# A change to a kernel

A Trainium2 kernel in Tile. Each change is traced through the code before it is run; then its result is given, and at the end why.

## The reference

~~~python
import jax, jax.numpy as jnp
from jax import lax
import numpy as np
D_MODEL = 1024
BATCH = 1
SEQ = 1024
DEPTH = 1
N_META = 16
GLA_HEADS = 4
GLA_DK = D_MODEL // 2
GLA_DV = D_MODEL
GLA_DKH = GLA_DK // GLA_HEADS
GLA_DVH = GLA_DV // GLA_HEADS
GLA_RANK = 16
GATE_TAU = 16.0
CHUNK = 64
META_PAD = CHUNK - N_META
CONF_CH = D_MODEL
CONF_K = 31
D_FF = 2816
FFN_K = 3
IN_WIDTHS = (GLA_DK, GLA_DK, GLA_DV, GLA_DV, GLA_RANK, 2 * CONF_CH, D_MODEL, D_MODEL)
N_IN = sum(IN_WIDTHS)
RMS_EPS = 1e-6
LN_EPS = 1e-5
kernel_name = "gla_conformer_gated_hybrid_block"
def split_points(widths):
    pts, acc = [], 0
    for w in widths[:-1]:
        acc += w
        pts.append(acc)
    return pts
def rms_norm(x, g):
    xf = x.astype(jnp.float32)
    y = xf * lax.rsqrt(jnp.mean(xf * xf, axis=-1, keepdims=True) + RMS_EPS)
    return (y * g.astype(jnp.float32)).astype(x.dtype)
def layer_norm(x, g, b):
    xf = x.astype(jnp.float32)
    mu = jnp.mean(xf, axis=-1, keepdims=True)
    var = jnp.mean(jnp.square(xf - mu), axis=-1, keepdims=True)
    y = (xf - mu) * lax.rsqrt(var + LN_EPS)
    return (y * g.astype(jnp.float32) + b.astype(jnp.float32)).astype(x.dtype)
def causal_dwconv(x, w, b):
    K, C = w.shape
    out = lax.conv_general_dilated(
        x, w[:, None, :].astype(x.dtype), window_strides=(1,), padding=[(K - 1, 0)],
        dimension_numbers=("NWC", "WIO", "NWC"), feature_group_count=C)
    return out + b.astype(x.dtype)
def gla_chunked(q, k, v, log_a):
    out_dtype = v.dtype
    q, k, v, log_a = (t.astype(jnp.float32) for t in (q, k, v, log_a))
    B, H, T, dk = q.shape
    dv = v.shape[-1]
    n = T // CHUNK
    def to_chunks(t):
        return jnp.moveaxis(t.reshape(B, H, n, CHUNK, t.shape[-1]), 2, 0)
    qc, kc, vc, ac = (to_chunks(t) for t in (q, k, v, log_a))
    mask = jnp.tril(jnp.ones((CHUNK, CHUNK), dtype=bool))[:, :, None]
    def step(S, inp):
        qi, ki, vi, ai = inp
        b = jnp.cumsum(ai, axis=-2)
        b_last = b[..., -1:, :]
        o_inter = jnp.einsum('bhck,bhkv->bhcv', qi * jnp.exp(b), S)
        diff = b[..., :, None, :] - b[..., None, :, :]
        decay = jnp.where(mask, jnp.exp(jnp.where(mask, diff, 0.0)), 0.0)
        scores = jnp.einsum('bhik,bhjk,bhijk->bhij', qi, ki, decay)
        o = o_inter + jnp.einsum('bhij,bhjv->bhiv', scores, vi)
        S_new = S * jnp.exp(b_last)[..., 0, :, None] + jnp.einsum(
            'bhck,bhcv->bhkv', ki * jnp.exp(b_last - b), vi)
        return S_new, o
    S0 = jnp.zeros((B, H, dk, dv), jnp.float32)
    _, oc = lax.scan(step, S0, (qc, kc, vc, ac))
    return jnp.moveaxis(oc, 0, 2).reshape(B, H, T, dv).astype(out_dtype)
def setup_inputs(seed: int = 0) -> dict:
    key = jax.random.key(seed)
    ks = jax.random.split(key, 24)
    nrm = lambda k, shape, s: jax.random.normal(k, shape, jnp.float32) * s
    return {
        "x": nrm(ks[0], (BATCH, SEQ, D_MODEL), 1.0),
        "meta_tokens": nrm(ks[1], (N_META, D_MODEL), 1.0),
        "norm_mix_g": 1.0 + nrm(ks[2], (DEPTH, D_MODEL), 0.02),
        "w_in": nrm(ks[3], (DEPTH, D_MODEL, N_IN), D_MODEL ** -0.5),
        "w_alpha_up": nrm(ks[4], (DEPTH, GLA_RANK, GLA_DK), GLA_RANK ** -0.5),
        "b_alpha": nrm(ks[5], (DEPTH, GLA_DK), 0.1),
        "gla_norm_g": 1.0 + nrm(ks[6], (DEPTH, GLA_DV), 0.02),
        "w_gla_o": nrm(ks[7], (DEPTH, GLA_DV, D_MODEL), GLA_DV ** -0.5),
        "conf_dw_w": nrm(ks[8], (DEPTH, CONF_K, CONF_CH), CONF_K ** -0.5),
        "conf_dw_b": nrm(ks[9], (DEPTH, CONF_CH), 0.02),
        "conf_ln_g": 1.0 + nrm(ks[10], (DEPTH, CONF_CH), 0.02),
        "conf_ln_b": nrm(ks[11], (DEPTH, CONF_CH), 0.02),
        "w_conf_o": nrm(ks[12], (DEPTH, CONF_CH, D_MODEL), CONF_CH ** -0.5),
        "w_out": nrm(ks[13], (DEPTH, D_MODEL, D_MODEL), D_MODEL ** -0.5),
        "norm_ffn_g": 1.0 + nrm(ks[14], (DEPTH, D_MODEL), 0.02),
        "w_up": nrm(ks[15], (DEPTH, D_MODEL, 2 * D_FF), D_MODEL ** -0.5),
        "ffn_dw_w": nrm(ks[16], (DEPTH, FFN_K, D_FF), FFN_K ** -0.5),
        "ffn_dw_b": nrm(ks[17], (DEPTH, D_FF), 0.02),
        "w_down": nrm(ks[18], (DEPTH, D_FF, D_MODEL), D_FF ** -0.5),
        "final_norm_g": 1.0 + nrm(ks[19], (D_MODEL,), 0.02),
    }
def reference(x, meta_tokens, norm_mix_g, w_in, w_alpha_up, b_alpha, gla_norm_g, w_gla_o,
              conf_dw_w, conf_dw_b, conf_ln_g, conf_ln_b, w_conf_o, w_out, norm_ffn_g,
              w_up, ffn_dw_w, ffn_dw_b, w_down, final_norm_g):
    B, S, D = x.shape
    L = S + N_META
    meta = jnp.broadcast_to(meta_tokens[None].astype(x.dtype), (B, N_META, D))
    h = jnp.concatenate([meta, x], axis=1)
    pts = split_points(IN_WIDTHS)
    seq_pad = [(0, 0), (0, 0), (META_PAD, 0), (0, 0)]
    def heads(t):
        return t.reshape(B, L, GLA_HEADS, -1).transpose(0, 2, 1, 3)
    for l in range(DEPTH):
        u = rms_norm(h, norm_mix_g[l])
        proj = u @ w_in[l]
        q, k, v, r, a_lr, c_in, g_gla, g_conf = jnp.split(proj, pts, axis=-1)
        log_a = jax.nn.log_sigmoid(
            (a_lr @ w_alpha_up[l] + b_alpha[l]).astype(jnp.float32)) / GATE_TAU
        qh = jnp.pad(heads(q) * (GLA_DKH ** -0.5), seq_pad)
        kh = jnp.pad(heads(k), seq_pad)
        vh = jnp.pad(heads(v), seq_pad)
        ah = jnp.pad(heads(log_a), seq_pad)
        o = gla_chunked(qh, kh, vh, ah)[:, :, META_PAD:]
        o = rms_norm(o.transpose(0, 2, 1, 3), gla_norm_g[l].reshape(GLA_HEADS, GLA_DVH))
        o = o.reshape(B, L, GLA_DV) * jax.nn.silu(r)
        br_gla = o @ w_gla_o[l]
        c1, c2 = jnp.split(c_in, 2, axis=-1)
        c = c1 * jax.nn.sigmoid(c2)
        c = causal_dwconv(c, conf_dw_w[l], conf_dw_b[l])
        c = layer_norm(c, conf_ln_g[l], conf_ln_b[l])
        br_conf = jax.nn.silu(c) @ w_conf_o[l]
        merged = jax.nn.sigmoid(g_gla) * br_gla + jax.nn.sigmoid(g_conf) * br_conf
        h = h + merged @ w_out[l]
        u = rms_norm(h, norm_ffn_g[l])
        a, bv = jnp.split(u @ w_up[l], 2, axis=-1)
        a = causal_dwconv(a, ffn_dw_w[l], ffn_dw_b[l])
        h = h + (jax.nn.silu(a) * bv) @ w_down[l]
    h = rms_norm(h, final_norm_g)
    return h[:, N_META:]
_drawn_inputs = setup_inputs
def setup_inputs(seed=0):
    import zlib
    import numpy as np
    out = dict(_drawn_inputs(seed))
    spreads = {}
    factors = {'norm_mix_g': 3.497,
     'b_alpha': 3.729,
     'gla_norm_g': 8.0,
     'conf_dw_b': 19.407,
     'conf_ln_g': 59.064,
     'conf_ln_b': 64.0,
     'norm_ffn_g': 12.124,
     'ffn_dw_b': 16.78,
     'final_norm_g': 8.046}
    for name, (base, spread) in spreads.items():
        noise = np.random.default_rng([zlib.crc32(name.encode()), seed]).standard_normal(out[name].shape)
        drawn = base * np.exp(spread * noise) if base else spread * noise
        out[name] = __import__('jax').numpy.asarray(drawn.astype(out[name].dtype))
    for name, factor in factors.items():
        out[name] = (out[name] * factor).astype(out[name].dtype)
    return out
~~~

## The kernel

This version passes the check below. Parts that the changes do not touch are left out, as marked.

~~~python
from collections import deque
from contextlib import ExitStack
import numpy as np
import concourse.bass as bass
import concourse.tile as tile
from concourse import mybir
from concourse.masks import make_identity
F32 = mybir.dt.float32
F32R = mybir.dt.float32r
U8 = mybir.dt.uint8
AF = mybir.ActivationFunctionType
ALU = mybir.AluOpType
P = 128
D = 1024
KT = D // P
SEQ = 1024
META = 16
L = SEQ + META
T0 = META - 2
LQ = L - T0
HEADS = 4
DVH = 256
CH = 128
NCH = SEQ // CH
TAU = 16.0
CONV_K = 31
DFF = 2816
FT = DFF // P
G = 2
RMS_EPS = 1e-6
LN_EPS = 1e-5
NSLOT = 34
SLOT = 1040
HA = 520
QA = HA // 2
CHUNKS_A = [(i * QA, QA) for i in range(4)]
CHUNKS_L = [(0, 348), (348, 346), (694, 346)]
HT = 516
QT = HT // 2
HEADS_UP = 4
HEADS_A = 4
CHUNKS_H = [(0, QT), (QT, QT), (HT, QT), (HT + QT, LQ - HT - QT)]
CHUNKS_Q = [(0, 342), (342, 342), (684, 342)]
BANDS = [64, 32, 16]
FINE = [8, 4, 2, 1]
PV = {}
_o = 0
for _n, _w in [("mix_g", KT), ("b_alpha", HEADS), ("gla_g", KT), ("dw_w", KT * CONV_K), ("dw_b", KT),
               ("ln_g", KT), ("ln_b", KT), ("ffn_g", KT), ("fdw_w", FT * 3), ("fdw_b", FT), ("fin_g", KT)]:
    PV[_n] = _o
    _o += _w
NPV = _o
def level_masks():
    m = np.zeros((P, len(FINE), CH), np.float32)
    j, i = np.arange(P)[:, None], np.arange(P)[None, :]
    for n, s in enumerate(FINE):
        m[:, n] = (j // (2 * s) == i // (2 * s)) & (j % (2 * s) < s) & (i % (2 * s) >= s)
    return m.reshape(P, -1)
def build(ctx, tc, xT, w_mix, w_o3, w_up, w_dn, w_au, pvec, masks, outT):
    nc = tc.nc
    V, S, PO, PE = nc.vector, nc.scalar, nc.gpsimd, nc.tensor
    cst = ctx.enter_context(tc.tile_pool(name="cst", bufs=1))
    slots = ctx.enter_context(tc.tile_pool(name="slots", bufs=NSLOT))
    wraw = ctx.enter_context(tc.tile_pool(name="wraw", bufs=3))
    wspl = ctx.enter_context(tc.tile_pool(name="wspl", bufs=4))
    sm = ctx.enter_context(tc.tile_pool(name="sm", bufs=2))
    uid = [0]
    banks = {}
    def open_banks(**pools):
        if "stack" in banks:
            banks["stack"].close()
            banks.clear()
        banks["stack"] = ExitStack()
        for name, (bufs, width) in pools.items():
            uid[0] += 1
            pool = tc.tile_pool(name=f"{name}_{uid[0]}", bufs=bufs, space=bass.MemoryType.PSUM)
            banks[name] = (banks["stack"].enter_context(pool), width)
    dr = ctx.enter_context(tc.tile_pool(name="dr", bufs=1, space=bass.MemoryType.DRAM))
    def slot(dt=F32, nm="s"):
        uid[0] += 1
        return slots.tile([P, SLOT], dt, tag="slot", name=f"{nm}_{uid[0]}")
    def bank(name):
        uid[0] += 1
        pool, width = banks[name]
        return pool.tile([P, width], F32, tag=name, name=f"{name}_{uid[0]}")
    def psum():
        return bank("prod")[:, :512] if "prod" in banks else bank("mm")
    def psumg():
        return bank("prod")[:, :512] if "prod" in banks else bank("g")
    open_banks(mm=(4, 512), g=(4, 512))
    def small(shape, tag, dt=F32, bufs=None):
        uid[0] += 1
        return sm.tile(shape, dt, tag=tag, name=f"{tag}_{uid[0]}", bufs=bufs)
    def tmp512():
        return small([P, HA], "t512", bufs=5)
    pv = cst.tile([P, NPV], F32, name="pv")
    ones = cst.tile([P, P], F32, name="ones")
    V.memset(ones, 1.0 / D)
    ident = cst.tile([P, P], F32, name="ident")
    make_identity(nc, ident)
    msk = cst.tile([P, len(FINE) * CH], U8, name="msk")
    Pt = cst.tile([P, SEQ], F32, name="Pt")
    PO.memset(Pt, 0.0)
    wau = cst.tile([P, 512], F32R, name="wau")
    nhalf = cst.tile([P, NCH + 1], F32, name="nhalf")
    V.memset(nhalf, -0.5)
    nba = cst.tile([P, HEADS], F32, name="nba")
    def pcol(name, i):
        return pv[:, PV[name] + i : PV[name] + i + 1]
    epsr = cst.tile([P, 1], F32, name="epsr")
    V.memset(epsr, RMS_EPS)
    epsl = cst.tile([P, 1], F32, name="epsl")
    V.memset(epsl, LN_EPS)
    def exp_ln_tables():
        tc.keep_in_program_order(S.preload_act_table_set("natural_log_exp_and_others"))
    def load_alpha(src):
        with tc.high_priority(offset=10000):
            raw = wraw.tile([P, 1024], F32, tag="raw", name="wr_a")
            hl = wspl.tile([P, 1024], F32R, tag="hi", name="wh_a")
            nc.sync.dma_start(raw, src)
            S.activation(hl, raw, AF.Copy)
            lo, full = (t.rearrange("p (k n) -> p k n", n=P)[:, :, 96:112] for t in (hl, raw))
            V.tensor_tensor(lo, full, lo.bitcast(F32), op=ALU.subtract)
        return hl, None
    def pin(ins):
        if rate["pinned"]:
            tc.keep_in_program_order(ins)
    def load_raw(src):
        uid[0] += 1
        raw = wraw.tile([P, 1024], F32, tag="raw", name=f"wr_{uid[0]}")[:, : src.shape[-1]]
        nc.sync.dma_start(raw, src)
        return raw
    def weight_pair(n):
        uid[0] += 1
        hi = wspl.tile([P, 1024], F32R, tag="hi", name=f"wh_{uid[0]}")[:, :n]
        lo = wspl.tile([P, 1024], F32R, tag="lo", name=f"wl_{uid[0]}")[:, :n]
        return hi, lo
    def split_w(raw, eng=None):
        hi, lo = weight_pair(raw.shape[-1])
        pin(S.activation(hi, raw, AF.Copy))
        (eng or V).tensor_tensor(lo, raw, hi.bitcast(F32), op=ALU.subtract)
        return hi, lo
    def split_from(src, raw):
        hi, lo = weight_pair(raw.shape[-1])
        pin(S.activation(lo, raw, AF.Copy, scale=-1.0))
        pin(S.activation(hi, raw, AF.Copy))
        nc.gpsimd.dma_start(lo, src, accum_op=ALU.add)
        return hi, lo
    def load_w(src, by_dma=False, ahead=4000):
        with tc.high_priority(offset=ahead):
            raw = load_raw(src)
            return split_from(src, raw) if by_dma else split_w(raw)
    def mm3(out, whi, wlo, pairs, cols, first=True, last=True):
        n = len(pairs)
        c0, c1 = cols
        if wlo is None:
            for k, (wk, (hi, lo)) in enumerate(pairs):
                PE.matmul(out, whi[:, wk], hi[:, c0:c1], start=first and k == 0, stop=False)
                PE.matmul(out, whi[:, wk], lo[:, c0:c1], start=False, stop=last and k == n - 1)
            return
        for k, (wk, (hi, lo)) in enumerate(pairs):
            PE.matmul(out, whi[:, wk], hi[:, c0:c1], start=first and k == 0, stop=False)
            PE.matmul(out, whi[:, wk], lo[:, c0:c1], start=False, stop=False)
            PE.matmul(out, wlo[:, wk], hi[:, c0:c1], start=False, stop=last and k == n - 1)
    def operand(t, n=2 * HT, eng=None):
        hi, lo = slot(F32R, "oph"), slot(F32R, "opl")
        split(t[:, :n], hi[:, :n], lo[:, :n], eng)
        return hi, lo
    def block(w, act, chunks, off, evac, mid=None):
        whi, wlo = w
        if mid:
            pts = [psum()[:, :n] for _, n in chunks]
            for k in range(KT):
                for (c0, n), pt in zip(chunks, pts):
                    mm3(pt, whi, wlo, [(slice(k * P, (k + 1) * P), act[k])], (off + c0, off + c0 + n), k == 0, k == KT - 1)
            rate["pinned"] = True
            mid()
            for (c0, n), pt in zip(chunks, pts):
                pin(evac(pt, c0, n))
            rate["pinned"] = False
            return
        pairs = [(slice(k * P, (k + 1) * P), act[k]) for k in range(KT)]
        for c0, n in chunks:
            pt = psum()
            mm3(pt[:, :n], whi, wlo, pairs, (off + c0, off + c0 + n))
            evac(pt[:, :n], c0, n)
            tick()
    def ublocks(items):
        ws = [next_w() for _ in items]
        for c0, n in CHUNKS_A:
            for (whi, wlo), (off, evac) in zip(ws, items):
                s0 = max(c0, off)
                m = c0 + n - s0
                pt = psum()[:, :m]
                for k in range(KT):
                    a0 = (k % 2) * HA + s0 % HA
                    mm3(pt, whi, wlo, [(slice(k * P, (k + 1) * P), uop[c0 // HA][k // 2])], (a0, a0 + m),
                        k == 0, k == KT - 1)
                evac(pt, s0 - off, m)
    def split(src, hi, lo, eng=None):
        pin(S.activation(hi, src, AF.Copy))
        (eng or V).tensor_tensor(lo, src, hi.bitcast(F32), op=ALU.subtract)
    def rsqrt_from(pt, out, n, eps, tmp):
        ms, a, _ = tmp
        V.tensor_scalar(ms, pt, eps, None, op0=ALU.add)
        S.activation(a, ms, AF.Ln)
        S.activation(a, a, AF.Exp, scale=-0.5)
        V.tensor_tensor(out, a, a, op=ALU.mult)
        V.scalar_tensor_tensor(out, out, -0.5, ms, op0=ALU.mult, op1=ALU.mult)
        V.scalar_tensor_tensor(out, out, 1.5, a, op0=ALU.add, op1=ALU.mult)
    def chunk_tmps(n):
        return [tmp512()[:, :n] for i in range(2)] + [None]
    conv_q, gla_q, ln_q = deque(), deque(), deque()
    rate = {"conv": 0.0, "gla": 0.0, "ln": 0.0, "conv_due": 0.0, "gla_due": 0.0, "ln_due": 0.0, "ahead": 10000, "pinned": False}
    active = []
    def step(q):
        if q is gla_q:
            if not active:
                active.append(q.popleft())
            done = next(active[0], None)
            if done is None:
                active.pop(0)
            else:
                active.append(active.pop(0))
                if done == 2 and q:
                    active.append(q.popleft())
            return
        while q:
            if next(q[0], None) is not None:
                return
            q.popleft()
    def pending(q):
        return q or (q is gla_q and active)
    def tick():
        for name, q in (("gla", gla_q), ("conv", conv_q), ("ln", ln_q)):
            rate[name + "_due"] = min(rate[name + "_due"] + rate[name], 64.0) if pending(q) else 0.0
            while rate[name + "_due"] >= 1.0 and pending(q):
                step(q)
                rate[name + "_due"] -= 1.0
    def drain(q):
        while pending(q):
            step(q)
    def pair(t, h):
        return t[:, : 2 * h].rearrange("p (e t) -> p e t", t=h)
    exp_ln_tables()
    xs = [[slot(nm="x") for _ in range(KT // 2)] for _ in range(2)]
    uop = [[(slot(F32R, "uh"), slot(F32R, "ul")) for _ in range(KT // 2)] for _ in range(2)]
    for ci, (c0, n) in enumerate(CHUNKS_A):
        hf, t0 = c0 // HA, c0 % HA
        with tc.high_priority(offset=(20000, 9500, 9250, 9000)[ci]):
            for k in range(KT):
                nc.sync.dma_start(pair(xs[hf][k // 2], HA)[:, k % 2, t0 : t0 + n], xT[k, :, c0 : c0 + n])
        if ci == 0:
            nc.scalar.dma_start(pv, pvec)
    for c0, n in CHUNKS_A:
        hf, t0 = c0 // HA, c0 % HA
        pt = psumg()
        for j in range(KT // 2):
            xa, xb = (pair(xs[hf][j], HA)[:, e, t0 : t0 + n] for e in range(2))
            sa, sb = tmp512(), tmp512()
            S.activation(sa[:, :n], xa, AF.Square)
            if c0:
                S.activation(sb[:, :n], xb, AF.Square)
            else:
                V.tensor_tensor(sb[:, :n], xb, xb, op=ALU.mult)
            V.tensor_tensor(sa[:, :n], sa[:, :n], sb[:, :n], op=ALU.add)
            PE.matmul(pt[:, :n], ones, sa[:, :n], start=(j == 0), stop=(j == KT // 2 - 1))
        rs = tmp512()
        rsqrt_from(pt[:, :n], rs[:, :n], n, RMS_EPS, chunk_tmps(n))
        for k in range(KT):
            xc = pair(xs[hf][k // 2], HA)[:, k % 2, t0 : t0 + n]
            V.scalar_tensor_tensor(xc, xc, pcol("mix_g", k), rs[:, :n], op0=ALU.mult, op1=ALU.mult)
            hi, lo = (pair(t, HA)[:, k % 2, t0 : t0 + n] for t in uop[hf][k // 2])
            split(xc, hi, lo, PO if k % 2 else V)
    NB_A, NB_Q, NB_K, NB_V, NB_R, NB_C1, NB_C2, NB_G, NB_H = 0, 1, 5, 9, 17, 25, 33, 41, 49
    seq = [w_mix[i] for i in (NB_A, NB_Q, NB_K)]
    w_alpha = seq[0]
    seq += [w_o3[8 + i] for i in range(8)] + [w_o3[i] for i in range(8)]
    seq += [w_o3[16 + i] for _ in range(2) for i in range(8)]
    wq = deque()
    wpos = [0]
    def prefetch(n):
        while wpos[0] < len(seq) and len(wq) < n:
            src = seq[wpos[0]]
            wq.append(load_alpha(src) if src is w_alpha else load_w(src, wpos[0] < 3, rate["ahead"]))
            wpos[0] += 1
    def next_w(ahead=1):
        prefetch(ahead + 1)
        return wq.popleft()
    def spool(nm, n, count=KT, dt=F32):
        return [dr.tile([P, n], dt, name=f"{nm}_d{i}") for i in range(count)]
    y_d, ys_d, og_d, gg_d, gc_d, sr_d, br_d = (spool(nm, LQ) for nm in ("y", "ys", "og", "gg", "gc", "sr", "br"))
    c_d, v_d = spool("c", L), spool("v", L)
    q_d, k_d = spool("q", LQ, HEADS), spool("k", L, HEADS)
    a_d = spool("a", L, 1, F32R)[0]
    ysum_d = spool("ysum", LQ, 1)[0]
    a_sb = slot(F32R, "a")
    def ev_a(pt, c0, n):
        sl = slice(c0, c0 + n)
        S.activation(a_sb[:, sl], pt, AF.Copy)
        V.tensor_tensor(a_sb[32:48, sl], pt[32:48], a_sb[32:48, sl].bitcast(F32), op=ALU.subtract)
    def copy_ev(dst, scale=1.0):
        return lambda pt, c0, n: S.activation(dst[:, c0 : c0 + n], pt, AF.Copy, scale=scale)
    q, k = slot(nm="q"), slot(nm="k")
    ublocks([(0, ev_a), (T0, copy_ev(q, float(P) ** -0.5)), (0, copy_ev(k))])
    nc.gpsimd.dma_start(a_d, a_sb[:, :L])
    nc.sync.dma_start(q_d[0], q[:, :LQ])
    nc.sync.dma_start(k_d[0], k[:, :L])
    rate["pinned"] = True
    wraw_a = slot(nm="wau")
    nc.sync.dma_start(wraw_a[:, :512], w_au)
    pin(S.activation(wau, wraw_a[:, :512], AF.Copy))
    V.tensor_tensor(wau[64:80, :], wraw_a[64:80, :512], wau[64:80, :].bitcast(F32), op=ALU.subtract)
    mraw = slot(nm="mraw")
    nc.sync.dma_start(mraw[:, : len(FINE) * CH], masks)
    pin(V.tensor_copy(msk, mraw[:, : len(FINE) * CH]))
    V.tensor_scalar(nba, pv[:, PV["b_alpha"] : PV["b_alpha"] + HEADS], -1.0, None, op0=ALU.mult)
    rate["pinned"] = False
    def log_alpha(h):
        a_sb = slot(F32R, "a")
        nc.gpsimd.dma_start(a_sb[:, :L], a_d)
        r = slot(nm="r")
        l = slot(nm="l")
        nb = slot(nm="nb")
        for c0, n in CHUNKS_L:
            pt = psumg()
            PE.matmul(pt[:, :n], wau[:, h * P : (h + 1) * P], a_sb[:, c0 : c0 + n], start=True, stop=True)
            S.activation(r[:, c0 : c0 + n], pt[:, :n], AF.Relu, bias=nba[:, h : h + 1], scale=-1.0)
            S.activation(l[:, c0 : c0 + n], pt[:, :n], AF.Abs, bias=pcol("b_alpha", h))
        S.activation(l[:, :L], l[:, :L], AF.Exp, scale=-1.0)
        S.activation(l[:, :L], l[:, :L], AF.Ln, bias=1.0)
        for c0, n in [(0, META)] + [(META + i * CH, CH) for i in range(NCH)]:
            V.tensor_tensor_scan(nb[:, c0 : c0 + n], r[:, c0 : c0 + n], l[:, c0 : c0 + n], initial=0.0,
                                 op0=ALU.add, op1=ALU.add)
        return nb
    def conv(i):
        c = slot(nm="c")
        nc.sync.dma_start(c[:, :L], c_d[i])
        yield 1
        y = slot(nm="y")
        taps = [META] + [j for j in range(CONV_K) if j != META]
        for j in taps:
            o = max(META - j, 0)
            src, dst, wcol = c[:, j + o - META : j - META + LQ], y[:, o:LQ], pcol("dw_w", i * CONV_K + j)
            if j == META:
                V.tensor_scalar(dst, src, wcol, pcol("dw_b", i), op0=ALU.mult, op1=ALU.add)
            else:
                V.scalar_tensor_tensor(dst, src, wcol, dst, op0=ALU.mult, op1=ALU.add)
            yield 1
        nc.sync.dma_start(y_d[i], y[:, :LQ])
        nc.gpsimd.dma_start(ysum_d, y[:, :LQ], **({"accum_op": ALU.add} if i else {}))
        yield 1
    def gla(h):
        q, k = reload(q_d[h], "q"), reload(k_d[h], "k")
        nb = log_alpha(h)
        yield 1
        vt = [reload(v_d[2 * h + d], "vT") for d in range(2)]
        yield 1
        kx = k[:, META : META + SEQ]
        qx = q[:, 1 : 1 + SEQ]
        nx = nb[:, META : META + SEQ]
        np_ = nb[:, META - 1 : META - 1 + SEQ]
        vtok = [slot(nm="vt"), slot(nm="vt")]
        vmeta = small([16, DVH], "vmeta", bufs=1)
        pt = psumg()
        for d in range(2):
            PE.transpose(pt[:16, d * P : (d + 1) * P], vt[d][:, :META], ident)
        S.activation(vmeta, pt[:16, :DVH], AF.Copy)
        for c2 in range(4):
            pt = psumg()
            for e in range(2):
                for d in range(2):
                    t0 = META + (2 * c2 + e) * CH
                    PE.transpose(pt[:, e * DVH + d * P : e * DVH + (d + 1) * P], vt[d][:, t0 : t0 + CH], ident)
            S.activation(vtok[c2 // 2][:, (c2 % 2) * 512 : (c2 % 2) * 512 + 512], pt, AF.Copy)
            yield 1
        def vc(c):
            return vtok[c // 4][:, (c % 4) * DVH : (c % 4 + 1) * DVH]
        nx3 = nx.rearrange("p (c t) -> p c t", t=CH)
        dec = small([P, NCH], "dec")
        S.activation(dec, nx3[:, :, CH - 1 : CH].rearrange("p c t -> p (c t)"), AF.Exp, scale=-1.0 / TAU)
        kd = slot(nm="kd")
        kd3 = kd[:, :SEQ].rearrange("p (c t) -> p c t", t=CH)
        V.tensor_tensor(kd3, nx3[:, :, CH - 1 : CH].broadcast_to([P, NCH, CH]), nx3, op=ALU.subtract)
        S.activation(kd[:, :SEQ], kd[:, :SEQ], AF.Exp, scale=-1.0 / TAU)
        V.tensor_tensor(kd[:, :SEQ], kd[:, :SEQ], kx, op=ALU.mult)
        km = small([P, 32], "km", bufs=1)
# ... lines 388 to 396 left out
        def level(s):
# ... lines 398 to 401 left out
            E = slot(nm="E")
# ... lines 403 to 427 left out
        def right(t, s):
            return t.rearrange("p (b t) -> p b t", t=2 * s)[:, :, s : 2 * s]
        def fine(n, s, lt, rt):
            pt = psumg()
            half = CH // 2
            for c in range(NCH):
                sl = slice(c * CH, (c + 1) * CH)
                PE.matmul(pt[:, c * half : (c + 1) * half].rearrange("p (b t) -> p b t", t=s), lt[:, sl],
                          right(rt[:, sl], s), start=True, stop=True)
            mk = right(msk[:, n * CH : (n + 1) * CH], s).rearrange("p (o b) t -> p o b t", o=1)
            V.copy_predicated(
                Pc.rearrange("p c (b t) -> p c b t", t=2 * s)[:, :, :, s : 2 * s],
                mk.broadcast_to([P, NCH, half // s, s]),
                pt.rearrange("p (c b t) -> p c b t", t=s, b=half // s))
# ... lines 442 to 488 left out
        sr = [reload(sr_d[2 * h + d], "sr") for d in range(2)]
# ... lines 490 to 492 left out
        def advance(c):
            kv_ps = psumg()
            PE.matmul(kv_ps[:, :DVH], kdT[:, c * CH : (c + 1) * CH], vc(c), start=True, stop=True)
            st2 = small([P, DVH], "st", bufs=4)
            V.scalar_tensor_tensor(st2, sts[-1], dec[:, c : c + 1], kv_ps[:, :DVH], op0=ALU.mult, op1=ALU.add)
            sts.append(st2)
        def output(c):
            op = psumg()
            PE.matmul(op[:, :DVH], qd[:, c * CH : (c + 1) * CH], sts[c], start=True, stop=False)
            PE.matmul(op[:, :DVH], Pt[:, c * CH : (c + 1) * CH], vc(c), start=False, stop=True)
            oc = o[c // 4][:, (c % 4) * DVH : (c % 4 + 1) * DVH]
            S.activation(oc, op[:, :DVH], AF.Copy)
            junk = tmp512()[:, :DVH]
            S.activation(junk, op[:, :DVH], AF.Square, accum_out=ss[:, c : c + 1])
# ... lines 507 to 542 left out
    def layer_norm():
        m, ysum = slot(nm="mean"), reload(ysum_d, "ysum")
        for _ in range(16):
            yield 1
        for c0, n in CHUNKS_Q:
# ... lines 548 to 552 left out
        for i in range(KT):
            y = reload(y_d[i], "yr")
            V.tensor_tensor(y[:, :LQ], y[:, :LQ], m[:, :LQ], op=ALU.subtract)
            nc.sync.dma_start(y_d[i], y[:, :LQ])
            S.activation(y[:, :LQ], y[:, :LQ], AF.Square)
            if i:
                V.tensor_tensor(total[:, :LQ], total[:, :LQ], y[:, :LQ], op=ALU.add)
            else:
                V.tensor_copy(total[:, :LQ], y[:, :LQ])
            yield 1
        exp_ln_tables()
        for c0, n in CHUNKS_Q:
            pt = psumg()
            PE.matmul(pt[:, :n], ones, total[:, c0 : c0 + n], start=True, stop=True)
            rsqrt_from(pt[:, :n], m[:, c0 : c0 + n], n, LN_EPS, chunk_tmps(n))
            yield 1
        for i in range(KT):
            y = reload(y_d[i], "yr")
            V.tensor_tensor(y[:, :LQ], y[:, :LQ], m[:, :LQ], op=ALU.mult)
            S.activation(y[:, :LQ], y[:, :LQ], AF.Silu, bias=pcol("ln_b", i), scale=pcol("ln_g", i))
            nc.sync.dma_start(ys_d[i], y[:, :LQ])
            yield 1
    def reload(src, nm):
        t = slot(nm=nm)
        nc.sync.dma_start(t[:, : src.shape[-1]], src)
        return t
    def unit_weights(src1, src2, ahead, full, by_dma):
        with tc.high_priority(offset=ahead):
            r1, r2 = load_raw(src1), load_raw(src2)
            w1 = None
            if full:
                w1 = split_from(src1, r1) if by_dma else split_w(r1)
            a11, a12, a21, a22 = r1[:, :512], r1[:, 512:], r2[:, :512], r2[:, 512:]
            s1, s2 = Pt[:, 512:], Pt[:, :512]
            PO.tensor_tensor(s1, a21, a22, op=ALU.add)
            PO.tensor_tensor(s2, s1, a11, op=ALU.subtract)
            PO.tensor_tensor(a11, a11, a21, op=ALU.subtract)
            PO.tensor_tensor(a12, a12, s2, op=ALU.subtract)
            if by_dma:
                w21 = split_w(Pt, PO)
                w34 = split_from(r1, r1)
                return w1, w21, w34, split_from(src2[:, 512:], a22)
            if full:
                w21, w34 = split_w(Pt), split_w(r1, PO)
            else:
                w34, w21 = split_w(r1), split_w(Pt)
            return w1, w21, w34, split_w(a22)
    def product(w, c0, op, h, onto=None, more=False):
        pt = bank("prod") if onto is None else onto
        whi, wlo = w
        for q in range(2):
            out = pt[:, q * 512 : q * 512 + h // 2]
            for k in range(4):
                hi, lo = op[k // 2]
                a0 = (k % 2) * h + q * h // 2
                wk = slice(c0 + k * P, c0 + (k + 1) * P)
                for x, y, n in ((whi, hi, 0), (whi, lo, 1), (wlo, hi, 2)):
                    PE.matmul(out, x[:, wk], y[:, a0 : a0 + h // 2], start=onto is None and k == n == 0,
                              stop=k == 3 and n == 2, skip_group_check=more or onto is not None)
        tick()
        return pt
    def unit_parts(h):
        def sums(pt):
            return pt.rearrange("p (q t) -> p q t", t=512)[:, :, : h // 2]
        def halves(t):
            return t[:, :h].rearrange("p (q t) -> p q t", t=h // 2)
        return sums, halves
    def unit_head(w1, ops, h):
        sums, halves = unit_parts(h)
        a = slot(nm="fa")
        p1 = halves(a[:, h:])
        S.activation(p1, sums(product(w1, 0, ops["B11"], h)), AF.Copy)
        V.tensor_tensor(halves(a), sums(product(w1, 512, ops["B21"], h)), p1, op=ALU.add)
        return p1, a
    def unit_products(ws, head, ops, h):
        w1, w21, w34, w2 = ws
        sums, halves = unit_parts(h)
        b = slot(nm="fb")
        b0, b1 = halves(b), halves(b[:, h:])
        if head:
            p1, a = head
            p3 = sums(product(w34, 512, ops["B22"], h))
            p5 = sums(product(w21, 512, ops[1], h))
            p7 = sums(product(w34, 0, ops[3], h))
            V.tensor_tensor(p1, sums(product(w21, 0, ops[2], h)), p1, op=ALU.add)
            V.tensor_tensor(b0, p7, p1, op=ALU.add)
            V.tensor_tensor(p1, p5, p1, op=ALU.add)
            V.tensor_tensor(b1, p5, b0, op=ALU.add)
            V.tensor_tensor(p1, p3, p1, op=ALU.add)
            V.tensor_tensor(b0, sums(product(w2, 0, ops[4], h)), b0, op=ALU.add)
            return a, b
        a = slot(nm="fa")
        a0, a1 = halves(a), halves(a[:, h:])
        chain = product(w1, 0, ops["B11"], h, more=True)
        S.activation(a1, sums(chain), AF.Copy)
        V.tensor_tensor(a0, sums(product(w1, 512, ops["B21"], h)), a1, op=ALU.add)
        product(w21, 0, ops[2], h, chain, more=True)
        S.activation(a1, sums(chain), AF.Copy)
        twin = product(w21, 512, ops[1], h, more=True)
        S.activation(b1, sums(twin), AF.Copy)
        product(w34, 0, ops[3], h, chain)
        S.activation(b0, sums(chain), AF.Copy)
        V.tensor_tensor(b1, b1, b0, op=ALU.add)
        product(w34, 512, ops["B22"], h, twin)
        V.tensor_tensor(a1, sums(twin), a1, op=ALU.add)
        V.tensor_tensor(b0, sums(product(w2, 0, ops[4], h)), b0, op=ALU.add)
        return a, b
    def differences(un, ops, h):
        w = slice(0, 2 * h)
        def minus(eng, out, x, y):
            eng.tensor_tensor(out[:, w], x[:, w], y[:, w], op=ALU.subtract)
        def made(name, x, y, eng=None):
            ops[name] = [operand(x, 2 * h), operand(y, 2 * h, eng)]
        (p0, p1, q0, q1), (r0, r1, t0, t1) = un
        minus(V, p0, r0, p0)
        if "B22" not in ops:
            ops["B22"] = [operand(t0, 2 * h)]
        minus(V, p1, r1, p1)
        if len(ops["B22"]) < 2:
            ops["B22"].append(operand(t1, 2 * h))
        minus(PO, r0, t0, r0)
        made(1, p0, p1)
        minus(PO, r1, t1, r1)
        minus(V, p0, t0, p0)
        minus(V, p1, t1, p1)
        made(3, r0, r1, PO)
        made(2, p0, p1, PO)
        minus(V, q0, q0, p0)
        minus(V, q1, q1, p1)
        made(4, q0, q1, PO)
    def split_all(raws):
        out = []
        def part(c0, n):
            for j, raw in enumerate(raws):
                if not c0:
                    out.append((slot(F32R, "sh"), slot(F32R, "sl")))
                hi, lo = out[j]
                split(raw[:, c0 : c0 + n], hi[:, c0 : c0 + n], lo[:, c0 : c0 + n])
        def rest():
            for c0, n in CHUNKS_Q[1:]:
                part(c0, n)
        return out, lambda: part(*CHUNKS_Q[0]), rest
    open_banks(prod=(4, 1024))
    C, GATE, QK, VAL, R = range(5)
    units = [u for i in range(8) for u in ((C, i, NB_C2 + i, NB_C1 + i), (GATE, i, NB_G + i, NB_H + i))]
    units += [(QK, h, NB_Q + h, NB_K + h) for h in range(1, HEADS)]
    units += [(VAL, h, NB_V + 2 * h, NB_V + 2 * h + 1) for h in range(HEADS)]
    units += [(R, h, NB_R + 2 * h, NB_R + 2 * h + 1) for h in range(HEADS)]
    def done(kind, i, a, b):
        if kind == C:
            S.activation(a[:, :L], a[:, :L], AF.Sigmoid)
            V.tensor_tensor(b[:, :L], b[:, :L], a[:, :L], op=ALU.mult)
            nc.sync.dma_start(c_d[i], b[:, :L])
            conv_q.append(conv(i))
            if i == KT - 1:
                conv_q.append(layer_norm())
        elif kind == GATE:
            for t, d in ((a, gg_d), (b, gc_d)):
                S.activation(t[:, T0:L], t[:, T0:L], AF.Sigmoid)
                nc.sync.dma_start(d[i], t[:, T0:L])
        elif kind == QK:
            S.activation(a[:, T0:L], a[:, T0:L], AF.Copy, scale=float(P) ** -0.5)
            nc.sync.dma_start(q_d[i], a[:, T0:L])
            nc.sync.dma_start(k_d[i], b[:, :L])
        else:
            for e, t in enumerate((a, b)):
                if kind == R:
                    S.activation(t[:, T0:L], t[:, T0:L], AF.Silu)
                    nc.sync.dma_start(sr_d[2 * i + e], t[:, T0:L])
                else:
                    nc.sync.dma_start(v_d[2 * i + e], t[:, :L])
    def weights_a(f):
        return unit_weights(w_mix[units[f][2]], w_mix[units[f][3]], 0 if f < 2 else 4000, f >= HEADS_A, True)
    ops = {"B11": uop[0][:2], "B21": uop[0][2:], "B22": uop[1][2:]}
    heads = [unit_head(load_w(w_mix[units[f][2]], True), ops, HA) for f in range(HEADS_A)]
    ws = [weights_a(0)]
    differences(xs, ops, HA)
    ws.append(weights_a(1))
    rate["conv"] = 1.9
    for f, (kind, i, _, _) in enumerate(units):
        if 0 < f < len(units) - 1:
            ws.append(weights_a(f + 1))
        done(kind, i, *unit_products(ws.pop(0), heads.pop(0) if heads else None, ops, HA))
    drain(conv_q)
    rate["conv"] = 0.0
    V.memset(Pt, 0.0)
    open_banks(mm=(4, 512), g=(4, 512))
    prefetch(2)
    cfp = [operand(reload(ys_d[i], "ys"), LQ) for i in range(KT)]
    gla_q.extend(gla(h) for h in range(HEADS))
    rate["gla"] = 5.8
    for i in range(KT):
        if i == KT - 2:
            drain(gla_q)
        if i == KT - 1:
            ogr = [reload(og_d[j], "ogr") for j in range(KT)]
            ogp, ogp_first, ogp_rest = split_all(ogr)
        gc = reload(gc_d[i], "gc")
        block(next_w(), cfp, CHUNKS_Q if i == KT - 1 else CHUNKS_H, 0,
              lambda pt, c0, n: V.tensor_tensor(gc[:, c0 : c0 + n], pt, gc[:, c0 : c0 + n], op=ALU.mult),
              ogp_first if i == KT - 1 else None)
        nc.sync.dma_start(br_d[i], gc[:, :LQ])
    rate["pinned"] = True
    ogp_rest()
    open_banks(prod=(4, 1024))
    mg = [[], []]
    for i in range(KT):
        rate["ahead"] = 4000 if i else 0
        rate["pinned"] = i == 0
        gg, br = reload(gg_d[i], "gg"), reload(br_d[i], "br")
        if i % 2 == 0:
            for half in mg:
                half.append((slot(F32R, "mh"), slot(F32R, "ml")))
        def ev(pt, c0, n):
            sl = slice(c0, c0 + n)
            d0 = (i % 2) * HT + c0 % HT
            hi, lo = mg[c0 // HT][i // 2]
            V.tensor_tensor(gg[:, sl], pt, gg[:, sl], op=ALU.mult)
            V.tensor_tensor(gg[:, sl], gg[:, sl], br[:, sl], op=ALU.add)
            split(gg[:, sl], hi[:, d0 : d0 + n], lo[:, d0 : d0 + n])
        block(next_w(), ogp, CHUNKS_H, 0, ev)
    def pair_cols(t, c0, n):
        return t[:, : 2 * HT].rearrange("p (k t) -> p k t", t=HT)[:, :, c0 : c0 + n]
    h1_d = [dr.tile([P, LQ], F32, name=f"h1_d{i}") for i in range(KT)]
# ... lines 777 to 782 left out
        for (c0, n), sq in zip(chunks, sums):
# ... lines 784 to 824 left out
    act_d = [dr.tile([P, 2 * SEQ], F32, name=f"act_d{j}") for j in range(FT // 2)]
    def unit_tail(f, a, b, y):
        V.tensor_scalar(y[:, :SEQ], a[:, 0:SEQ], pcol("fdw_w", 3 * f), pcol("fdw_b", f), op0=ALU.mult, op1=ALU.add)
        for j in (1, 2):
            V.scalar_tensor_tensor(y[:, :SEQ], a[:, j : j + SEQ], pcol("fdw_w", 3 * f + j), y[:, :SEQ],
                                   op0=ALU.mult, op1=ALU.add)
        S.activation(y[:, :SEQ], y[:, :SEQ], AF.Silu)
        V.tensor_tensor(y[:, :SEQ], y[:, :SEQ], b[:, 2 : 2 + SEQ], op=ALU.mult)
        (nc.gpsimd if f == FT - 1 else nc.sync).dma_start(act_d[f // 2][:, f % 2 * SEQ : (f % 2 + 1) * SEQ], y[:, :SEQ])
        return y
    ops = {"B11": B11, "B21": B21}
    def weights_up(f):
        return unit_weights(w_up[f], w_up[FT + f], 0 if f < 2 else 4000, f >= HEADS_UP, False)
    heads = [unit_head(load_w(w_up[0]), ops, HT)]
    for _ in due:
        pass
    heads += [unit_head(load_w(w_up[f]), ops, HT) for f in range(1, HEADS_UP)]
    ws = [weights_up(0)]
    differences(un, ops, HT)
    ws.append(weights_up(1))
    for f in range(FT):
        if 0 < f < FT - 1:
            ws.append(weights_up(f + 1))
        w = ws.pop(0)
        if f == FT - 1:
            heads.append(unit_head(w[0], ops, HT))
        done = unit_products(w, heads.pop(0) if heads else None, ops, HT)
        if f < FT - 1:
            last_y = unit_tail(f, *done, slot(nm="fy"))
    def load_act(hf, j):
        raw = slot(nm="ar")
        src = act_d[j].rearrange("p (e t) -> p e t", t=SEQ)[:, :, hf * 512 : (hf + 1) * 512]
        nc.gpsimd.dma_start(raw[:, :1024].rearrange("p (e t) -> p e t", t=512), src)
        return operand(raw, 1024, PO if hf == 0 and j in (8, 9) else V)
    on_pool = (1, 4)
    pieces = [(0, 8), (8, 16), (16, FT)]
    groups = [(0, 1), (2, 3), (4, 5), (6,), (7,)]
    seq[:] = [w_dn[n][:, a * P : b * P] for _ in range(2) for ns in groups for a, b in pieces for n in ns]
    wpos[0] = 3
    seq[:0] = [None] * 3
    def finish(hf, c0, cn, h2, pt):
        rs = tmp512()[:, :cn]
        rsqrt_from(pt, rs, cn, RMS_EPS, chunk_tmps(cn))
        yield 1
        for m in range(KT):
            h = h2[m // 2][:, (m % 2) * 512 + c0 : (m % 2) * 512 + c0 + cn]
            if m in on_pool:
                PO.tensor_tensor(h, h, rs, op=ALU.mult)
            else:
                V.scalar_tensor_tensor(h, h, pcol("fin_g", m), rs, op0=ALU.mult, op1=ALU.mult)
            if m % 2:
                t0 = hf * 512 + c0
                src = h2[m // 2][:, :1024].rearrange("p (e t) -> p e t", t=512)[:, :, c0 : c0 + cn]
                (nc.sync if m % 4 == 1 else nc.scalar).dma_start(
                    outT[m - 1 : m + 1, :, t0 : t0 + cn].rearrange("e p t -> p e t"), src)
            yield 1
    rate["ahead"], rate["pinned"] = 0, True
    acts = []
    for j in range(FT // 2):
        if j == FT // 2 - 1:
            hi, lo = slot(F32R, "oph"), slot(F32R, "opl")
            for e, y in enumerate((last_y, unit_tail(FT - 1, *done, slot(nm="fy")))):
                h = slice(e * 512, (e + 1) * 512)
                split(y[:, :512], hi[:, h], lo[:, h])
            acts.append((hi, lo))
            break
        acts.append(load_act(0, j))
        if j in (1, 5, 9):
            prefetch(len(wq) + 1)
# ... lines 894 to 903 left out
        def column(n):
            return h2[n // 2][:, (n % 2) * 512 : (n % 2) * 512 + 512]
        def rows(pt, n, piece, w, c0, cn):
            for f in range(*pieces[piece]):
                a0 = (f % 2) * 512 + c0
                mm3(pt, w[0], w[1], [(slice(f % 8 * P, (f % 8 + 1) * P), acts[f // 2])], (a0, a0 + cn),
                    f == 0, f == FT - 1)
# ... lines 911 to 948 left out
        for _ in due:
            pass
        due = finish(hf, *chunks[-1], h2, stats[-1])
    for _ in due:
        pass
    banks["stack"].close()
def blocks(w):
    k, n = w.shape
    return w.reshape(k // P, P, n // P, P).transpose(2, 1, 0, 3).reshape(n // P, P, k)
def kernel(**inputs):
# ... lines 959 to 969 left out
    w_mix = blocks(np.concatenate([wa, w_in[:, :3072], w_in[:, 3088:]], axis=1))
# ... lines 971 to 983 left out
    args = [nc.dram_tensor(f"in_{k}", v.shape, mybir.dt.from_np(v.dtype), kind="ExternalInput").ap()
            for k, v in arrays.items()]
    outT = nc.dram_tensor("outT", (KT, P, SEQ), F32, kind="ExternalOutput").ap()
# ... lines 987 to 992 left out
~~~

## The check

Each version is built for the chip and then run in the instruction-level simulator with its race detector on. The run must end, and the outputs must be finite and agree with the reference within bounds. A version can fail by a data race, a semaphore race, a deadlock, NaN or inf, wrong values, a read of memory that it has not written, or a refusal by the build. The simulator fills memory that was never written with NaN and refuses most reads of bytes that still belong to an earlier tile. Tile gives a tile its slot at its first write; tiles of one tag take their slots in the order in which the code first writes them, while other ready work may be reordered; a deadlock over slots is found when the kernel is built.

## Change 1, to the kernel above

~~~diff
--- before.py
+++ after.py
@@ -29,7 +29,7 @@
 G = 2
 RMS_EPS = 1e-6
 LN_EPS = 1e-5
-NSLOT = 34
+NSLOT = 35
 SLOT = 1040
 HA = 520
 QA = HA // 2
@@ -62,7 +62,7 @@
     cst = ctx.enter_context(tc.tile_pool(name="cst", bufs=1))
     slots = ctx.enter_context(tc.tile_pool(name="slots", bufs=NSLOT))
     wraw = ctx.enter_context(tc.tile_pool(name="wraw", bufs=3))
-    wspl = ctx.enter_context(tc.tile_pool(name="wspl", bufs=4))
+    wspl = ctx.enter_context(tc.tile_pool(name="wspl", bufs=3))
     sm = ctx.enter_context(tc.tile_pool(name="sm", bufs=2))
     uid = [0]
     banks = {}
@@ -185,8 +185,8 @@
             mm3(pt[:, :n], whi, wlo, pairs, (off + c0, off + c0 + n))
             evac(pt[:, :n], c0, n)
             tick()
-    def ublocks(items):
-        ws = [next_w() for _ in items]
+    def ublocks(items, ahead=1):
+        ws = [next_w(ahead) for _ in items]
         for c0, n in CHUNKS_A:
             for (whi, wlo), (off, evac) in zip(ws, items):
                 s0 = max(c0, off)
@@ -197,6 +197,20 @@
                     mm3(pt, whi, wlo, [(slice(k * P, (k + 1) * P), uop[c0 // HA][k // 2])], (a0, a0 + m),
                         k == 0, k == KT - 1)
                 evac(pt, s0 - off, m)
+                tick()
+    def ublock_last(off, evac, mid):
+        whi, wlo = next_w()
+        spans = [(c0, max(c0, off), c0 + QA - max(c0, off)) for c0, _ in CHUNKS_A]
+        pts = [psum()[:, :m] for _, _, m in spans]
+        for k in range(KT):
+            for (c0, s0, m), pt in zip(spans, pts):
+                a0 = (k % 2) * HA + s0 % HA
+                mm3(pt, whi, wlo, [(slice(k * P, (k + 1) * P), uop[c0 // HA][k // 2])], (a0, a0 + m), k == 0, k == KT - 1)
+        rate["pinned"] = True
+        mid()
+        for (_, s0, m), pt in zip(spans, pts):
+            pin(evac(pt, s0 - off, m))
+        rate["pinned"] = False
     def split(src, hi, lo, eng=None):
         pin(S.activation(hi, src, AF.Copy))
         (eng or V).tensor_tensor(lo, src, hi.bitcast(F32), op=ALU.subtract)
@@ -273,7 +287,10 @@
             hi, lo = (pair(t, HA)[:, k % 2, t0 : t0 + n] for t in uop[hf][k // 2])
             split(xc, hi, lo, PO if k % 2 else V)
     NB_A, NB_Q, NB_K, NB_V, NB_R, NB_C1, NB_C2, NB_G, NB_H = 0, 1, 5, 9, 17, 25, 33, 41, 49
-    seq = [w_mix[i] for i in (NB_A, NB_Q, NB_K)]
+    FIRST = [NB_A, NB_Q, NB_K, NB_V, NB_V + 1]
+    LATER = [n + i for h in range(1, HEADS) for n, i in ((NB_Q, h), (NB_K, h), (NB_V, 2 * h), (NB_V, 2 * h + 1))]
+    LATER += [NB_R + i for i in range(4, 8)]
+    seq = [w_mix[i] for i in FIRST + LATER]
     w_alpha = seq[0]
     seq += [w_o3[8 + i] for i in range(8)] + [w_o3[i] for i in range(8)]
     seq += [w_o3[16 + i] for _ in range(2) for i in range(8)]
@@ -282,7 +299,7 @@
     def prefetch(n):
         while wpos[0] < len(seq) and len(wq) < n:
             src = seq[wpos[0]]
-            wq.append(load_alpha(src) if src is w_alpha else load_w(src, wpos[0] < 3, rate["ahead"]))
+            wq.append(load_alpha(src) if src is w_alpha else load_w(src, wpos[0] < len(FIRST + LATER), rate["ahead"]))
             wpos[0] += 1
     def next_w(ahead=1):
         prefetch(ahead + 1)
@@ -306,6 +323,9 @@
     nc.gpsimd.dma_start(a_d, a_sb[:, :L])
     nc.sync.dma_start(q_d[0], q[:, :LQ])
     nc.sync.dma_start(k_d[0], k[:, :L])
+    u_d = spool("u", L, 2)
+    for e in range(2):
+        nc.sync.dma_start(u_d[e], xs[1][e][:, :L])
     rate["pinned"] = True
     wraw_a = slot(nm="wau")
     nc.sync.dma_start(wraw_a[:, :512], w_au)
@@ -350,11 +370,8 @@
         nc.sync.dma_start(y_d[i], y[:, :LQ])
         nc.gpsimd.dma_start(ysum_d, y[:, :LQ], **({"accum_op": ALU.add} if i else {}))
         yield 1
-    def gla(h):
-        q, k = reload(q_d[h], "q"), reload(k_d[h], "k")
+    def gla(h, q, k, vt):
         nb = log_alpha(h)
-        yield 1
-        vt = [reload(v_d[2 * h + d], "vT") for d in range(2)]
         yield 1
         kx = k[:, META : META + SEQ]
         qx = q[:, 1 : 1 + SEQ]
@@ -581,7 +598,7 @@
             r1, r2 = load_raw(src1), load_raw(src2)
             w1 = None
             if full:
-                w1 = split_from(src1, r1) if by_dma else split_w(r1)
+                w1 = split_w(r1)
             a11, a12, a21, a22 = r1[:, :512], r1[:, 512:], r2[:, :512], r2[:, 512:]
             s1, s2 = Pt[:, 512:], Pt[:, :512]
             PO.tensor_tensor(s1, a21, a22, op=ALU.add)
@@ -692,12 +709,15 @@
             for c0, n in CHUNKS_Q[1:]:
                 part(c0, n)
         return out, lambda: part(*CHUNKS_Q[0]), rest
+    vt = [slot(nm="vT"), slot(nm="vT")]
+    ublocks([(0, copy_ev(vt[0]))])
+    ublocks([(0, copy_ev(vt[1]))], 0)
+    for d in range(2):
+        nc.sync.dma_start(v_d[d], vt[d][:, :L])
     open_banks(prod=(4, 1024))
-    C, GATE, QK, VAL, R = range(5)
+    C, GATE, R = range(3)
     units = [u for i in range(8) for u in ((C, i, NB_C2 + i, NB_C1 + i), (GATE, i, NB_G + i, NB_H + i))]
-    units += [(QK, h, NB_Q + h, NB_K + h) for h in range(1, HEADS)]
-    units += [(VAL, h, NB_V + 2 * h, NB_V + 2 * h + 1) for h in range(HEADS)]
-    units += [(R, h, NB_R + 2 * h, NB_R + 2 * h + 1) for h in range(HEADS)]
+    units += [(R, h, NB_R + 2 * h, NB_R + 2 * h + 1) for h in range(2)]
     def done(kind, i, a, b):
         if kind == C:
             S.activation(a[:, :L], a[:, :L], AF.Sigmoid)
@@ -710,17 +730,10 @@
             for t, d in ((a, gg_d), (b, gc_d)):
                 S.activation(t[:, T0:L], t[:, T0:L], AF.Sigmoid)
                 nc.sync.dma_start(d[i], t[:, T0:L])
-        elif kind == QK:
-            S.activation(a[:, T0:L], a[:, T0:L], AF.Copy, scale=float(P) ** -0.5)
-            nc.sync.dma_start(q_d[i], a[:, T0:L])
-            nc.sync.dma_start(k_d[i], b[:, :L])
         else:
             for e, t in enumerate((a, b)):
-                if kind == R:
-                    S.activation(t[:, T0:L], t[:, T0:L], AF.Silu)
-                    nc.sync.dma_start(sr_d[2 * i + e], t[:, T0:L])
-                else:
-                    nc.sync.dma_start(v_d[2 * i + e], t[:, :L])
+                S.activation(t[:, T0:L], t[:, T0:L], AF.Silu)
+                nc.sync.dma_start(sr_d[2 * i + e], t[:, T0:L])
     def weights_a(f):
         return unit_weights(w_mix[units[f][2]], w_mix[units[f][3]], 0 if f < 2 else 4000, f >= HEADS_A, True)
     ops = {"B11": uop[0][:2], "B21": uop[0][2:], "B22": uop[1][2:]}
@@ -733,22 +746,43 @@
         if 0 < f < len(units) - 1:
             ws.append(weights_a(f + 1))
         done(kind, i, *unit_products(ws.pop(0), heads.pop(0) if heads else None, ops, HA))
-    drain(conv_q)
-    rate["conv"] = 0.0
     V.memset(Pt, 0.0)
     open_banks(mm=(4, 512), g=(4, 512))
-    prefetch(2)
-    cfp = [operand(reload(ys_d[i], "ys"), LQ) for i in range(KT)]
-    gla_q.extend(gla(h) for h in range(HEADS))
-    rate["gla"] = 5.8
+    rate["conv"], rate["gla"] = 1.0, 2.1
+    q, k, vt = reload(q_d[0], "q"), reload(k_d[0], "k"), [reload(v_d[d], "vT") for d in range(2)]
+    uop[1][:2] = [operand(reload(u_d[e], "x"), L) for e in range(2)]
+    gla_q.append(gla(0, q, k, vt))
+    for h in range(1, HEADS):
+        q, k, vt = slot(nm="q"), slot(nm="k"), [slot(nm="vT")]
+        items = [(T0, copy_ev(q, float(P) ** -0.5)), (0, copy_ev(k)), (0, copy_ev(vt[0]))]
+        if h == 1:
+            ublocks(items)
+        else:
+            for item in items:
+                ublocks([item])
+        vt.append(slot(nm="vT"))
+        ublocks([(0, copy_ev(vt[1]))])
+        gla_q.append(gla(h, q, k, vt))
+    def ev_r(dst):
+        return lambda pt, c0, n: S.activation(dst[:, c0 : c0 + n], pt, AF.Silu)
+    for i in range(4, KT):
+        sr = slot(nm="sr")
+        if i < KT - 1:
+            ublocks([(T0, ev_r(sr))])
+        else:
+            drain(gla_q)
+            drain(conv_q)
+            cfp, cfp_first, cfp_rest = split_all([reload(ys_d[j], "ys") for j in range(KT)])
+            ublock_last(T0, ev_r(sr), cfp_first)
+        nc.sync.dma_start(sr_d[i], sr[:, :LQ])
+    rate["pinned"] = True
+    cfp_rest()
+    rate["pinned"] = False
     for i in range(KT):
-        if i == KT - 2:
-            drain(gla_q)
         if i == KT - 1:
-            ogr = [reload(og_d[j], "ogr") for j in range(KT)]
-            ogp, ogp_first, ogp_rest = split_all(ogr)
+            ogp, ogp_first, ogp_rest = split_all([reload(og_d[j], "ogr") for j in range(KT)])
         gc = reload(gc_d[i], "gc")
-        block(next_w(), cfp, CHUNKS_Q if i == KT - 1 else CHUNKS_H, 0,
+        block(next_w(), cfp, CHUNKS_Q, 0,
               lambda pt, c0, n: V.tensor_tensor(gc[:, c0 : c0 + n], pt, gc[:, c0 : c0 + n], op=ALU.mult),
               ogp_first if i == KT - 1 else None)
         nc.sync.dma_start(br_d[i], gc[:, :LQ])
@@ -860,8 +894,8 @@
     pieces = [(0, 8), (8, 16), (16, FT)]
     groups = [(0, 1), (2, 3), (4, 5), (6,), (7,)]
     seq[:] = [w_dn[n][:, a * P : b * P] for _ in range(2) for ns in groups for a, b in pieces for n in ns]
-    wpos[0] = 3
-    seq[:0] = [None] * 3
+    wpos[0] = len(FIRST + LATER)
+    seq[:0] = [None] * wpos[0]
     def finish(hf, c0, cn, h2, pt):
         rs = tmp512()[:, :cn]
         rsqrt_from(pt, rs, cn, RMS_EPS, chunk_tmps(cn))
~~~

### Trace

1. Hunks in order.
   - `NSLOT` goes from 34 to 35 and `wspl` from 4 to 3 buffers (tags `hi`, `lo`).
   - `ublocks` gains `ahead` and a `tick()` per chunk. `ublock_last` is new: four `mm` banks, then `mid`, then the evacuations.
   - `seq` now starts with 5 `FIRST` weights and 16 `LATER` weights. The `by_dma` bound and the later `wpos` offset follow that length.
   - `u_d` is new: two DRAM tiles copied from `xs[1][0..1]`.
   - `gla` takes `q`, `k`, `vt` as arguments.
   - `unit_weights` uses `split_w` for `w1`.
   - The V blocks of head 0 run before the unit phase. The QK and VAL units go, and the R units shrink to `range(2)`.
   - After the units, heads 1 to 3 and R blocks 4 to 6 run through `ublocks` while `gla` and `conv` step in `tick`; R block 7 runs through `ublock_last`. `gla_q` and `conv_q` are drained at i = 7, and the old drain at `KT - 2` goes.

2. Space. One slot adds 1040 × 4 = 4160 bytes per partition. One buffer less for each of `hi` and `lo` frees 2 × 4096 = 8192 bytes. The total falls.

3. Does the three-item `ublocks` need a fourth `hi` buffer? The third `next_w(1)` prefetches one further weight while three are held. Its first write waits for the first weight's last matmul, which the held weights and PSUM evacuations can reach. `rate["pinned"]` is False there, so `pin` adds no order to those splits. Nothing in that chain waits on the fourth weight.

4. Does a weight stay in `wq` through the unit phase? After the first `ublocks`, `wq` holds `NB_V`. The `vt[0]` call fetches `NB_V + 1` and pops `NB_V`; the `vt[1]` call with `ahead` 0 pops the other. `wq` is empty, so all three buffers are free. A full unit allocates `w1`, `w21`, `w34`, `w2` and uses `w1` first, so the fourth pair can take `w1`'s slot.

5. Weight order. `FIRST` gives A, Q0, K0, V0, V1. Each later head consumes Q, K, V(2h), V(2h+1): three items and one for h = 1, then single items. Then `NB_R + 4` to `NB_R + 7` serve i = 4 to 7, matching `LATER`'s tail. For the down phase, `seq[:0] = [None] * wpos[0]` pads by 21, equal to `wpos`, so `w_dn` starts at index 21.

6. Is `uop[1][:2]` valid after the units? Of `uop`, the units use `uop[0]` and `uop[1][2:]` only. `differences` changes `xs[1][0]` and `xs[1][1]` in place, but `nc.sync.dma_start(u_d[e], xs[1][e][:, :L])` stands earlier in the code, so Tile orders it ahead of the overwrite. `reload(u_d[e], "x")` writes 1040 columns and `operand(..., L)` splits 1040, the two halves of 520 that `a0` indexes.

7. `ublock_last`. The spans for `off = T0 = 14` are (0, 14, 246), then three of 260. That is four `psum()` tiles on an `mm` pool of 4. All matmuls precede `mid()`, so the `uop` slots are released without needing an evacuation. At that point 16 `uop` and 8 `ys` slots are live, 24 of 35, and the 16 `cfp` slots take the remainder and then the released ones.

8. Slots while `gla` overlaps the blocks include 16 `uop` slots, up to four for the next head, conv's `c` and `y` or layer_norm's tiles, and the active head. The peak inside `gla` lies partly in left-out lines (level), so it cannot be totalled.

9. Who writes each spilled tile before its reader?
   - `q_d[0]`, `k_d[0]`: written after the first `ublocks`.
   - `v_d[0..1]`: written before the units.
   - Heads 1 to 3 receive `q`, `k` and `vt` directly in SBUF, after their evacuations.
   - `c_d`, `gg_d`, `gc_d`: still written by `done`.
   - `sr_d[0..3]`: the two R units, through `sr_d[2 * i + e]` with i = 0, 1.
   - `sr_d[4..7]`: `nc.sync.dma_start(sr_d[i], sr[:, :LQ])` at the end of each trip of the i loop.

10. The readers of `sr_d` are in `gla`: `sr = [reload(sr_d[2 * h + d], "sr") for d in range(2)]`. No hunk touches this line. It sits between the levels and `def advance(c)`, inside the generator. Head 0 reads 0, 1; head 1 reads 2, 3; head 2 reads 4, 5; head 3 reads 6, 7.

11. When does head 3 execute that line? `gla_q.append(gla(h, q, k, vt))` for h = 3 happens before the i loop. Trips of the loop:
    - i = 4: block, then the store to `sr_d[4]`.
    - i = 6: block, then the store to `sr_d[6]`.
    - i = 7: the else branch. `drain(gla_q)` runs every active generator to its end, head 3 included. Only afterwards does `ublock_last(T0, ev_r(sr), cfp_first)` compute R block 7, and only after that does `nc.sync.dma_start(sr_d[i], ...)` write `sr_d[7]`.

    So `reload(sr_d[7], "sr")` is traced at or before the drain, while the sole writer of `sr_d[7]` is traced after it.

12. Could an earlier writer fill `sr_d[7]`? With `(R, h, ...) for h in range(2)`, `2 * i + e` reaches at most 3. The units that used to write 4 to 7 are removed, and `spool("sr", LQ)` only declares the tile. Could Tile put the later store first? It derives dependencies from code order, which makes the store a write after the read, so it is held behind the load. No schedule lets block 7 arrive before head 3 loads it.

13. A side question: can head 3 also reach `sr_d[6]` too early, or head 2 `sr_d[4]`? That depends on the yields in left-out lines. `sr_d[7]` does not, since `drain` finishes the generator whatever the step count.

14. The consequence. The bytes of `sr_d[7]` have had no write in the run when head 3's reload asks for them. If the read went through, the fill value would be NaN and would pass through the gate into `og_d` and onward; the read itself comes first. The `Silu` result for block 7 is then stored with no reader left.

15. Forecast. The weight buffers, banks, `u_d` and the weight order close on the lines above; slot pressure stays open and only possible. The certain fault on every schedule is head 3's load of `sr_d[7]`, forced by `drain(gla_q)` ahead of the block that produces it. It should show as a read of memory that was never written.

Verdict before the run: it reads memory that it has not written, or goes out of bounds (chance of passing: 4 in 100).

### Result

The version produced NaN or inf.

~~~text
NonfiniteError: sr_d4_431 has 131328 nan elements, 100%
~~~

## Trying a fix

Step 13 left open what the message shows: `sr_d4` is entirely NaN, and 131328 = 128 × 1026 is the whole [P, LQ] tile. Head 2 reads `sr_d[4]` through `reload(sr_d[2 * h + d], "sr")`; its writer is now the i = 4 trip, traced after `gla(2, ...)` was queued and stepped by `tick()`. The load likely comes first, its yields being left out. The slip covers `sr_d[4]` to `sr_d[7]`; step 11 holds for 7. The change's `range(2)` for R units set it off. A repair must write all eight before any head starts, yet leave four blocks for the overlap. Gate blocks 6 and 7 fit: `gla` is not their reader, and `gg_d`, `gc_d` are read after `ublock_last`. Moving only the drain would leave head 2 early.

~~~diff
--- before.py
+++ after.py
@@ -290,5 +290,5 @@
     FIRST = [NB_A, NB_Q, NB_K, NB_V, NB_V + 1]
     LATER = [n + i for h in range(1, HEADS) for n, i in ((NB_Q, h), (NB_K, h), (NB_V, 2 * h), (NB_V, 2 * h + 1))]
-    LATER += [NB_R + i for i in range(4, 8)]
+    LATER += [n + i for i in (6, 7) for n in (NB_G, NB_H)]
     seq = [w_mix[i] for i in FIRST + LATER]
     w_alpha = seq[0]
@@ -717,6 +717,7 @@
     open_banks(prod=(4, 1024))
     C, GATE, R = range(3)
-    units = [u for i in range(8) for u in ((C, i, NB_C2 + i, NB_C1 + i), (GATE, i, NB_G + i, NB_H + i))]
-    units += [(R, h, NB_R + 2 * h, NB_R + 2 * h + 1) for h in range(2)]
+    units = [u for i in range(6) for u in ((C, i, NB_C2 + i, NB_C1 + i), (GATE, i, NB_G + i, NB_H + i))]
+    units += [(C, i, NB_C2 + i, NB_C1 + i) for i in (6, 7)]
+    units += [(R, h, NB_R + 2 * h, NB_R + 2 * h + 1) for h in range(HEADS)]
     def done(kind, i, a, b):
         if kind == C:
@@ -764,16 +765,16 @@
         ublocks([(0, copy_ev(vt[1]))])
         gla_q.append(gla(h, q, k, vt))
-    def ev_r(dst):
-        return lambda pt, c0, n: S.activation(dst[:, c0 : c0 + n], pt, AF.Silu)
-    for i in range(4, KT):
-        sr = slot(nm="sr")
-        if i < KT - 1:
-            ublocks([(T0, ev_r(sr))])
+    def ev_g(dst):
+        return lambda pt, c0, n: S.activation(dst[:, c0 : c0 + n], pt, AF.Sigmoid)
+    for i, dst_d in [(i, d) for i in (6, 7) for d in (gg_d, gc_d)]:
+        gate = slot(nm="gate")
+        if i < KT - 1 or dst_d is gg_d:
+            ublocks([(T0, ev_g(gate))])
         else:
             drain(gla_q)
             drain(conv_q)
             cfp, cfp_first, cfp_rest = split_all([reload(ys_d[j], "ys") for j in range(KT)])
-            ublock_last(T0, ev_r(sr), cfp_first)
-        nc.sync.dma_start(sr_d[i], sr[:, :LQ])
+            ublock_last(T0, ev_g(gate), cfp_first)
+        nc.sync.dma_start(dst_d[i], gate[:, :LQ])
     rate["pinned"] = True
     cfp_rest()
~~~

Four R units store all of `sr_d` before `gla(0, ...)` is queued. Gates 6 and 7 are stored before the loops that read them. The counts stay at 18 units, 16 `LATER` weights and four late blocks, each with one slot, so the tick totals and slot demand should match the version that reached this message. The remaining risk is a fault in the overlapped phase, such as a PSUM ordering error, that the NaN hid. Chance of passing: 82 in 100.

The patched version passed the check.

The patched version passed: with all eight `sr_d` tiles stored before any head is queued, the NaN is gone, and the moved gates built and ran; it was not run on a chip. This cures the fault and keeps four late blocks, giving up only which ones. "The slip covers `sr_d[4]` to `sr_d[7]`" is unproven for `sr_d[6]`, whose order rests on left-out yields. "Before any head starts" is more than needed: each store need only precede its own head's reload.

## Why change 1 failed

The deciding rule is Tile's: it orders accesses to a tile as the code is traced, so a load traced before a store cannot receive that store's data. Before the change, R units for all `HEADS` stored every `sr` tile ahead of `gla_q.extend(gla(h) for h in range(HEADS))`. On a chip (not run), the early loads would fetch stale DRAM contents by the same order: harm.

The trace in hindsight. Steps 9 to 12 hold: an R block is stored after the `gla` head that reads it.

In step 15, "It should show as a read of memory that was never written" is false as to the form of the report, and so is the verdict's class: the run was stopped for the NaN contents, under `NonfiniteError`. Those contents are the fill of a tile that had had no write, and the message names that tile and not `og_d`, as step 14's "the read itself comes first" has it. The tile reported is head 2's, not `sr_d[7]` of head 3.

Step 13 left `sr_d[4]` open because of left-out yields; the message settles it as read too early. `sr_d[6]` is not settled by any run, and `sr_d[7]` stands on `drain(gla_q)` alone. Step 8's slot peak rested on left-out lines; the message reports no slot fault, and the patched version passes with `NSLOT` at 35.

To carry over. When producers move from before to after the start of interleaved generators, take each DRAM tile that a generator reloads and check that its store is traced before the earliest step, in a tick or a drain, at which that reload can be traced.
